# A change to a kernel

A Trainium2 kernel in Tile. Each change is traced through the code before it is run; then its result is given, and at the end why.

## The inputs

From the reference program:

~~~python
D_MODEL = 1024
BATCH = 1
SEQ = 2048
DEPTH = 1
DEC_BATCH = 1
DEC_SEQ = 512
PAST_LEN = 128
N_META = 16
GRID_W = 64
NA_HEADS = 8
NA_HEAD_DIM = 64
NA_WIDTH = NA_HEADS * NA_HEAD_DIM
NA_WIN_ROWS = 8
NA_WIN_COLS = 16
WA_Q_HEADS = 8
WA_KV_HEADS = 2
WA_HEAD_DIM = 64
WA_WIDTH = WA_Q_HEADS * WA_HEAD_DIM
WA_KV_WIDTH = WA_KV_HEADS * WA_HEAD_DIM
WINDOW = 128
BLOCK = 128
T5_BUCKETS = 32
T5_MAX_DIST = 128
RMS_EPS = 1e-6
NEG_INF = -1e30
IN_SIZES = (NA_WIDTH, NA_WIDTH, NA_WIDTH, NA_WIDTH,
            WA_WIDTH, WA_KV_WIDTH, WA_KV_WIDTH, WA_WIDTH,
            D_MODEL, D_MODEL)
IN_WIDTH = sum(IN_SIZES)
kernel_name = 'hybrid_na_window_gqa_encoder'
_drawn_inputs = setup_inputs
def setup_inputs(seed: int = 0) -> dict:
    key = jax.random.key(seed)
    ks = jax.random.split(key, 12)
    nrm = jax.random.normal
    return {
        'x_prompt': nrm(ks[0], (BATCH, SEQ, D_MODEL), jnp.float32),
        'x_sample': nrm(ks[1], (DEC_BATCH, DEC_SEQ, D_MODEL), jnp.float32),
        'meta_tokens': nrm(ks[2], (N_META, D_MODEL), jnp.float32),
        'norm_g': 1.0 + 0.05 * nrm(ks[3], (DEPTH, D_MODEL), jnp.float32),
        'w_in': nrm(ks[4], (DEPTH, D_MODEL, IN_WIDTH), jnp.float32) * D_MODEL ** -0.5,
        'na_rpb': 0.5 * nrm(ks[5], (DEPTH, NA_HEADS, 2 * NA_WIN_ROWS - 1, 2 * NA_WIN_COLS - 1), jnp.float32),
        'sink_logit': nrm(ks[6], (DEPTH, WA_Q_HEADS), jnp.float32),
        'w_proj_a': nrm(ks[7], (DEPTH, NA_WIDTH, D_MODEL), jnp.float32) * NA_WIDTH ** -0.5,
        'w_proj_b': nrm(ks[8], (DEPTH, WA_WIDTH, D_MODEL), jnp.float32) * WA_WIDTH ** -0.5,
        'w_out': nrm(ks[9], (DEPTH, D_MODEL, D_MODEL), jnp.float32) * D_MODEL ** -0.5,
        't5_bias': 0.5 * nrm(ks[10], (T5_BUCKETS, WA_Q_HEADS), jnp.float32),
        'final_g': 1.0 + 0.05 * nrm(ks[11], (D_MODEL,), jnp.float32),
    }
def setup_inputs(seed=0):
    import zlib
    import numpy as np
    out = dict(_drawn_inputs(seed))
    spreads = {}
    factors = {'meta_tokens': 3.479, 'norm_g': 8.0, 'na_rpb': 2.69, 'sink_logit': 8.0, 't5_bias': 3.852}
    for name, (base, spread) in spreads.items():
        noise = np.random.default_rng([zlib.crc32(name.encode()), seed]).standard_normal(out[name].shape)
        drawn = base * np.exp(spread * noise) if base else spread * noise
        out[name] = __import__('jax').numpy.asarray(drawn.astype(out[name].dtype))
    for name, factor in factors.items():
        out[name] = (out[name] * factor).astype(out[name].dtype)
    return out
~~~

## The kernel

This version passes the check below. Parts that the changes do not touch are left out, as marked.

~~~python
from contextlib import ExitStack, nullcontext
from itertools import chain, islice
import concourse.bass as bass
import concourse.tile as tile
from concourse import mybir
from concourse.masks import make_identity
from concourse._compat import with_exitstack
F32 = mybir.dt.float32
F32R = mybir.dt.float32r
I32 = mybir.dt.int32
AF = mybir.ActivationFunctionType
ALU = mybir.AluOpType
PSUM = bass.MemoryType.PSUM
DRAM = bass.MemoryType.DRAM
P = 128
D_MODEL = 1024
KT = D_MODEL // P
N_META = 16
GRID_W = 64
# ... lines 20 to 22 left out
WTOK = 512
# ... lines 24 to 26 left out
CG = ((0, 24), (8, 32), (24, 32), (40, 24))
META_COLS = (8, 24, 40)
# ... lines 29 to 66 left out
def encoder_block(ctx: ExitStack, tc: tile.TileContext, xT, x_end, w_in, w_pa, w_pb, w_o, norm_g, final_g,
# ... lines 68 to 70 left out
    dram = ctx.enter_context(tc.tile_pool(name="dram", bufs=1, space=DRAM))
# ... lines 72 to 74 left out
    qb_d = {(w, p): dt(f"qb{w}{p}", [P, 2, WTOK]) for w in range(NWIN) for p in range(4)}
    ka_d = [dt(f"ka{p}", [P, 2, TOK]) for p in range(4)]
    kam_d = [dt(f"kam{p}", [P, 2, GRID_W]) for p in range(4)]
    kb_d = dt("kb", [P, 2, 2, TOK])
    kbm_d = dt("kbm", [P, 2, 2, EXTRA])
    va_d = [dt(f"va{p}", [2, TOK // GRID_W * 8, 8, P]) for p in range(4)]
    va0_d = [dt(f"va0{p}", [2, P, 6, P]) for p in range(4)]
    vrow_d = [dt(f"vrow{p}", [8, 8, 2, P]) for p in range(4)]
    vb_d = dt("vb", [TOK, 2, P])
    vbm_d = dt("vbm", [N_META, 2, P])
    z_d = {(b, w, p): dt(f"z{b}{w}{p}", [P, WTOK]) for b in "ab" for w in range(NWIN) for p in range(4)}
# ... lines 86 to 104 stand in the diff
        return last_move[0]
    def mm3(ps, wh, wl, uh, ul, first, last):
        nc.tensor.matmul(ps, wh, uh, start=first, stop=False)
        nc.tensor.matmul(ps, wh, ul, start=False, stop=False)
        nc.tensor.matmul(ps, wl, uh, start=False, stop=last)
    def rsqrt(small, sq, m, nc_):
        ve, hv, r, t = (small.tile([P, 8], F32, tag=f"rs{i}", name=f"rs{i}")[:m, :nc_] for i in range(4))
        nc.vector.tensor_scalar(ve, sq, 1.0 / D_MODEL, EPS, ALU.mult, ALU.add)
        nc.vector.tensor_scalar(r.bitcast(I32), ve.bitcast(I32), 1, None, ALU.arith_shift_right)
        nc.vector.tensor_scalar(r.bitcast(I32), r.bitcast(I32), -1.0, float(0x5F3759DF), ALU.mult, ALU.add)
        nc.vector.tensor_scalar(hv, ve, -0.5, None, ALU.mult)
        for _ in range(3):
            if nc_ == 1:
                nc.vector.scalar_tensor_tensor(t, r, hv, r, ALU.mult, ALU.mult)
            else:
                nc.vector.tensor_mul(t, r, hv)
# ... lines 121 to 132 stand in the diff
                             ident[:m, None, :m].broadcast_to([m, nc_, m]),
                             r[:m, :, None].broadcast_to([m, nc_, m]))
    def spread(psum, tag, dg, m, nc_):
# ... lines 136 to 141 stand in the diff
    def fetch_w(src):
        raw = wpool.tile([P, KT * P], F32, tag="wraw", name="wraw")
        if len(src.shape) == 3:
            move(raw.rearrange("p (a f) -> p a f", a=2), src.rearrange("a p f -> p a f"))
        else:
            move(raw, src)
        return raw
    def split_part(h, l, r, eng=None):
        nc.scalar.copy(h, r)
        low[0] = (eng or lo_eng[0]).tensor_sub(l, r, f32(h)).ins
    def split_w(raw, engines=()):
        wt = wpool.tile([P, 2, KT * P], F32R, tag="wt", name="wt")
        for i, c in enumerate(range(0, KT * P, 4 * P)):
            split_part(wt[:, 0, c : c + 4 * P], wt[:, 1, c : c + 4 * P], raw[:, c : c + 4 * P], *engines[i : i + 1])
        return wt
    class Weights:
        def __init__(self, srcs):
# ... lines 159 to 161 left out
            self.split(0)
# ... lines 163 to 165 left out
        def split(self, i):
            if i < len(self.srcs):
                self.wt[i] = split_w(self.raw.pop(i))
        def next(self):
# ... lines 170 to 172 left out
            self.split(i + 1)
            return self.wt.pop(i)
    last = ExitStack()
    uxp = last.enter_context(tc.tile_pool(name="uxp", bufs=1, side="right"))
    ev = last.enter_context(tc.tile_pool(name="ev", bufs=4, side="right"))
    UW = WTOK + N_META
    PITCH = WTOK + GRID_W
    def split(out_h, out_l, src, scale=None):
        if scale is None:
            nc.scalar.copy(out_h, src)
            nc.vector.tensor_sub(out_l, src, f32(out_h))
        else:
            nc.scalar.mul(out_h, src, scale)
            nc.vector.scalar_tensor_tensor(out_l, src, scale, f32(out_h), ALU.mult, ALU.subtract)
    def project(wt, u, c0, n, pool, tag):
        ps = pool.tile([P, WTOK], F32, tag=tag, name="mm")
        for k in range(KT):
            s = slice(k * P, (k + 1) * P)
            mm3(ps[:, :n], wt[:, 0, s], wt[:, 1, s], u[0][:, k, c0 : c0 + n], u[1][:, k, c0 : c0 + n],
                k == 0, k == KT - 1)
# ... lines 193 to 200 left out
    def combine(dst, ps, other):
        if other is None:
            nc.scalar.copy(dst, ps)
        else:
            mark[0] = other[0](dst, ps, other[1]).ins
    def put_act(dst, func, ps, other):
        t = ev.tile([P, 2, WTOK], F32, tag="ev", name="eva")[:, 0, :]
# ... lines 208 to 211 left out
        if func == AF.Tanh:
            nc.scalar.activation(t, src, func, scale=0.5)
            nc.vector.tensor_scalar(t, t, 0.5, 0.5, ALU.mult, ALU.add)
# ... lines 215 to 220 left out
        for ps in project(wt, u, 0, WTOK, pool, tag):
# ... lines 222 to 225 left out
    up = sb.enter_context(tc.tile_pool(name="up", bufs=1))
    st = sb.enter_context(tc.tile_pool(name="st", bufs=2))
    ph.enter_context(tc.manual_schedule(engines={mybir.EngineType.PE, mybir.EngineType.SP}))
    ps_mm = ph.enter_context(tc.tile_pool(name="ps_mm", bufs=5, space=PSUM))
    ps_t = ph.enter_context(tc.tile_pool(name="ps_t", bufs=3, space=PSUM))
    def operand(i, shape, name):
        return (up if i < 5 else uxp).tile(shape, F32R, tag=f"u{i}", name=name)
    def prep_last(meta):
        w = NWIN - 1
        uh, ul = (operand(i, [P, KT, PITCH], f"u4{i}") for i in (5, 6))
        us[w] = (uh, ul, us[w][2] if w in us else uxp.tile([P, UW + N_META], F32, tag="rs4", name="rs4")[:, :UW])
        rs = us[w][2]
        for k in range(0, KT, 2):
            rows = xT[k * P : (k + 2) * P]
            xt = ev.tile([P, 2, WTOK], F32, tag="ev", name="xt")
            move(xt, rows[:, w * WTOK : (w + 1) * WTOK].rearrange("(k p) t -> p k t", p=P))
            if meta and k == 0:
                xm = st.tile([P, KT, N_META], F32, tag="xm", name="xm", bufs=1)
                move(xm, xT[:, TOK:].rearrange("(k p) t -> p k t", p=P))
            for j in range(2):
# ... lines 246 to 248 left out
                nc.vector.scalar_tensor_tensor(ul[:, k + j, :WTOK], xt[:, j, :], g, f32(h), ALU.mult, ALU.subtract)
            if meta:
                nc.scalar.activation(xt, xt, AF.Square)
                if k == 0:
                    nc.vector.tensor_add(rs[:, :WTOK], xt[:, 0, :], xt[:, 1, :])
                else:
                    for j in range(2):
                        nc.vector.tensor_add(rs[:, :WTOK], rs[:, :WTOK], xt[:, j, :])
        if not meta:
            return
        t = ev.tile([P, WTOK], F32, tag="t", name="xms", bufs=3)
        a, b = (t[:, i * P : (i + 1) * P].rearrange("p (k m) -> p k m", m=N_META) for i in range(2))
        nc.vector.tensor_mul(a, xm, ng[:, :, None].broadcast_to([P, KT, N_META]))
        mh, ml = uh[:, :, WTOK:UW], ul[:, :, WTOK:UW]
        nc.scalar.copy(mh, a)
        nc.vector.tensor_sub(ml, a, f32(mh))
        nc.scalar.activation(b, xm, AF.Square)
        for n in (4, 2):
            nc.vector.tensor_add(b[:, :n], b[:, :n], b[:, n : 2 * n])
        nc.vector.tensor_add(rs[:, WTOK:], b[:, 0], b[:, 1])
        yield
        sq = st.tile([P, 32], F32, tag="sq", name="sq", bufs=1)[:, :5]
        nc.vector.memset(sq, 1.0)
        v = ps_t.tile([P, WTOK], F32, tag="vt", name="fin_v")
        for c in range(4):
            nc.tensor.matmul(v[:, c : c + 1], rs[:, c * P : (c + 1) * P], ones[:, 0:1], start=True, stop=True)
        nc.tensor.matmul(v[:N_META, 4:5], rs[:, WTOK:], ones[:, 0:1], start=True, stop=True)
        nc.scalar.copy(sq[:, :4], v[:, :4])
        nc.scalar.copy(sq[:N_META, 4:5], v[:N_META, 4:5])
        r = rsqrt(uxp, sq, P, 5)
        dgs = [ev.tile([P, WTOK], F32, tag="t", name="rs_dg", bufs=3) for _ in range(2)]
        diagonal(dgs[0], r[:, :4], P)
        diagonal(dgs[1], r[:N_META, 4:5], N_META)
        yield
        for dg, c0, m, nc_ in (dgs[0], 0, P, 4), (dgs[1], WTOK, N_META, 1):
            nc.scalar.copy(rs[:, c0 : c0 + nc_ * m], spread(ps_t, "vt", dg, m, nc_)[:, : nc_ * m])
        yield
    b11, b12, b21, b22 = range(4)
    def scale(x, kk, j, rss):
        g = ng[:, kk + 4 * (j // 2) : kk + 4 * (j // 2) + 1]
        nc.vector.scalar_tensor_tensor(x, x, g, rss[j % 2], ALU.mult, ALU.mult)
    def part(ops, i, kk, src):
        h = ops[i][:, 0, kk, :]
        nc.scalar.copy(h, src)
# ... lines 293 to 303 left out
    def prep_first(sp, wa, loaded):
        sub = nc.vector.tensor_sub
        tts = sp.tile([P, 2, WTOK], F32, tag="tt", name="tt")
        rss = [sp.tile([P, WTOK], F32, tag=f"rs{i}", name=f"rsp{i}") for i in range(2)]
        xs = [st.tile([P, 4, WTOK], F32, tag="x0", name="x0", bufs=1)]
# ... lines 309 to 318 left out
        for i, eng in ((1, nc.gpsimd), (0, nc.vector)):
            for j in (i, 2 + i):
                for kk in (0, 2):
                    sq = ev.tile([P, 2, WTOK], F32, tag="ev", name="sq")
                    nc.scalar.activation(sq, xs[j][:, kk : kk + 2], AF.Square)
                    if j == i and kk == 0:
                        eng.tensor_add(rss[i], sq[:, 0, :], sq[:, 1, :])
                    else:
                        for y in range(2):
                            eng.tensor_add(rss[i], rss[i], sq[:, y, :])
        yield
        v = ps_t.tile([P, WTOK], F32, tag="vt", name="fin_v")
        for i in range(2):
            for c in range(4):
                nc.tensor.matmul(v[:, 4 * i + c : 4 * i + c + 1], rss[i][:, c * P : (c + 1) * P], ones[:, 0:1],
                                 start=True, stop=True)
        r = rsqrt(uxp, v[:, :8], P, 8)
        dgs = [ev.tile([P, WTOK], F32, tag="t", name="rs_dg", bufs=3) for _ in range(2)]
        for i in range(2):
            diagonal(dgs[i], r[:, 4 * i : 4 * i + 4], P)
        yield
        for i in range(2):
            nc.scalar.copy(rss[i], spread(ps_t, "vt", dgs[i], P, 4))
        yield
        ops = operands(wa)
        for kk in range(4):
            x = [t[:, kk] for t in xs]
            t1, t3, t2, t4 = x[b12], tts[:, 0, :], tts[:, 1, :], x[b21]
            with after_mark():
                scale(x[b12], kk, b12, rss)
                scale(x[b22], kk, b22, rss)
                sub(t3, x[b22], x[b12])
            yield
            with after_mark():
                scale(x[b11], kk, b11, rss)
# ... lines 354 to 356 left out
            yield
            with after_mark():
                sub(t2, x[b22], t1)
                part(ops, 3, kk, t1)
                scale(x[b21], kk, b21, rss)
            yield
            with after_mark():
                part(ops, 2, kk, t2)
                part(ops, 1, kk, x[b21])
                sub(t4, x[b21], t2)
            yield
        yield "last"
        last_operands(ops, ((5, xs[b21]), (6, xs[b22])))
    def prep_ahead(w):
        x0 = st.tile([P, 4, WTOK], F32, tag="x0", name="xa", bufs=1)
        x = x0[:, 2:4]
        for n in range(KT):
            k, i = n // 2 * 2, n % 2
            move(x, xT[k * P : (k + 2) * P, (w + i) * WTOK : (w + i + 1) * WTOK].rearrange("(k p) t -> p k t", p=P))
            yield
            acc = x0[:, i]
            nc.scalar.activation(x, x, AF.Square)
            if n < 2:
                nc.gpsimd.tensor_add(acc, x[:, 0, :], x[:, 1, :])
            else:
# ... lines 382 to 397 stand in the diff
                move(x0[:, 2 * half : 2 * half + 2],
# ... lines 399 to 409 stand in the diff
                scale(x[j], kk, j, rss)
            nc.vector.tensor_sub(tt[:, 0], x[b22], x[b12])
            nc.vector.tensor_sub(x[b12], x[b12], x[b11])
            nc.vector.tensor_sub(tt[:, 1], x[b22], x[b12])
            t4 = ev.tile([P, 2, WTOK], F32, tag="ev", name="t4")[:, 0]
            nc.vector.tensor_sub(t4, x[b21], tt[:, 1])
            yield
            move(pre_d[:, kk, 0:4], x0)
            move(pre_d[:, kk, 4:6], tt)
            move(pre_d[:, kk, 6], t4)
            yield
    def prep_end():
        t = st.tile([P, 4, WTOK], F32R, tag="x0", name="wos", bufs=1)
        for c in range(2):
            for k in range(KT):
# ... lines 425 to 432 left out
    def prep_second(sp, wa):
        ts = []
        def load(kk):
# ... lines 436 to 438 left out
            ts.append(t)
# ... lines 440 to 442 left out
        x3 = st.tile([P, 4, WTOK], F32, tag="x0", name="x0", bufs=1)
        yield
        ops = operands(wa)
        for kk in range(4):
            for i, j in (4, 3), (0, 0), (3, 1), (2, 4), (1, 2):
                with after_mark():
                    part(ops, i, kk, ts[kk][:, j])
# ... lines 450 to 460 left out
    def later(steps, fn, *args):
        queue.append([steps, fn, args])
    def tick():
# ... lines 464 to 467 left out
        for _, fn, args in due:
            fn(*args)
    def put_q(br, w, p, ps, other):
        src = ps
        if other is not None:
            src = ev.tile([P, WTOK], F32, tag="t", name="tq", bufs=3)
            combine(src, ps, other)
        e = ev.tile([P, 2, WTOK], F32R, tag="ev", name="evq")
# ... lines 476 to 480 left out
        split(hi, lo, src)
# ... lines 482 to 485 left out
    def put_k(br, w, p, src):
        e = ev.tile([P, 2, WTOK], F32R, tag="ev", name="evk")
        split(e[:, 0, :], e[:, 1, :], src, 0.125)
        ws = slice(w * WTOK, (w + 1) * WTOK)
# ... lines 490 to 494 left out
    km = st.tile([P, 2, GRID_W], F32R, tag="km", name="km", bufs=1)
    def put_k_meta(br, p, src):
        c0, n = (META_COLS[0], len(META_COLS)) if br == "a" else (0, 1)
        if p == 0:
            nc.vector.memset(f32(km), 0.0)
        hi, lo = (km[:, i, c0 : c0 + n * N_META].rearrange("p (n m) -> p n m", m=N_META) for i in range(2))
        split(hi, lo, src[:, None, :].broadcast_to([P, n, N_META]), 0.125)
# ... lines 502 to 506 left out
    def transposed(dst, src, nch, n):
        tp = ps_t.tile([P, WTOK], F32, tag="vt", name="vt")
        for c in range(nch):
            nc.tensor.transpose(tp[:n, c * P : (c + 1) * P], src[:, c * P : c * P + n], ident)
        tv = tp[:n, : nch * P].rearrange("p (c g f) -> p c g f", g=2, f=64)
        dv = dst[:n, :, :nch].rearrange("p g c (h f) -> p c g h f", h=2)
        split(dv[:, :, :, 0, :], dv[:, :, :, 1, :], tv)
    def put_v_blocks(br, w, p, t):
        e = ev.tile([P, 2, WTOK], F32R, tag="ev", name="evv").rearrange("p i t -> p (i t)")
        ev4 = e.rearrange("p (b i f) -> p b i f", i=2, f=32)
        h, l = ev4[:, :, 0], ev4[:, :, 1]
        for x in range(2) if br == "a" else ():
            c = slice(x * 256, (x + 1) * 256)
# ... lines 520 to 522 left out
        nc.scalar.copy(h, f32(l))
# ... lines 524 to 526 left out
    def store_v_blocks(br, w, p, e, q):
        rows, g, f0 = slice(32 * q, 32 * q + 32), q // 2, q % 2 * 32
        for x in range(2):
# ... lines 530 to 533 left out
            else:
                c0 = 64 * x + f0
# ... lines 536 to 539 left out
        vn = ev.tile([P, 2, 4, P], F32R, tag="ev", name="vn")
# ... lines 541 to 617 left out
    def alone(f, wt, held):
        w = NWIN - 1
        u = us[w]
        rs = u[2]
# ... lines 622 to 632 left out
        for c0, n in (0, 256), (256, 272):
# ... lines 634 to 675 left out
        yield dict(x1=x1, p6=x2[:, :, lo], p5=x2[:, :, hi], p7=x3,
                   p4=x4[:, :, lo], p3=x4[:, :, hi])
    def sides_first(raws, x1):
        ss = [t[:, i] for t in (ev.tile([P, 2, WTOK], F32, tag="ev", name="s") for _ in range(2)) for i in range(2)]
        steps = sides(raws, x1, ss, nc.vector, None)
# ... lines 681 to 686 left out
        for kk in range(4):
# ... lines 688 to 692 left out
    def bank(name):
        return ps_mm.tile([P, WTOK], F32, tag="mm", name=name)
# ... lines 695 to 707 left out
    def pairs(pp, wa, wb, fs, a, x, raw1, ahead, at, opening):
        u = us[wa]
        add = nc.vector.tensor_add
        tail = None
        def close(f1, f2, x, a, e, u2):
# ... lines 713 to 715 left out
            store(f1, wb, e, (add, u2))
        def step(j, place):
            if (j, place) in at:
                next(ahead)
        lag[0] = 2
        raws = [fetch_pair(pp, fs[1], raw1)]
        for j, (f1, f2) in enumerate(fs):
            end = j + 1 == len(fs)
            step(j, 0)
            pool = ev if end else pp[1]
# ... lines 726 to 729 left out
            if j + 2 < len(fs):
                raws.append(fetch_pair(pp, fs[j + 2]))
# ... lines 732 to 734 left out
            if end:
                opening()
                g, b = bank("pg"), bank("pb")
# ... lines 738 to 740 left out
            e = bank("pe")
            product(e, x["p5"], u[3], True)
            if not end:
                with tc.issue_after(copied[0]):
                    nxt = sides_next(pp, raws.pop(0))
# ... lines 746 to 748 left out
            if not end:
                store(f2, wb, e, (add, u3))
                tail = (f1, f2, x, a, e, u2)
                x = nxt
        def last_sum():
            add(u2, e, u2)
            store(f1, wb, b, (add, u2))
        return (lambda: store(f2, wb, e, (add, u3)), lambda: store(f2, wa, g, (add, u3)), last_sum)
    def beside(fs, raws, wts, own, wa, steps, at):
        held = [own, None if own is None else []]
# ... lines 759 to 761 left out
        at = list(at)
        q = 0
        for i, f in enumerate(fs):
            if i:
                wts.append(split_w(raws[i + 1]))
                if i + 3 < len(ws):
                    raws.append(fetch_w(w_in[ws[i + 3]]))
            for _ in alone(f, wts[i], held):
# ... lines 770 to 776 left out
                while at and at[0] <= q:
                    at.pop(0)
                    next(steps)
                tick()
        for r in steps:
# ... lines 782 to 785 left out
        a = begin(both[0][0], wa, wts[-1], us[wa], ev)
        with tc.issue_after(copied[0]):
            for _ in steps:
# ... lines 789 to 795 left out
    def start_w(fs):
# ... lines 797 to 799 left out
        raws.append(fetch_w(w_in[fs[1]]))
        raws.append(fetch_w(w_in[fs[2]]))
        yield
        wts.append(split_w(raws[1]))
        raws.append(fetch_w(w_in[fs[3]]))
        yield
    def pass_(wa, a, first, raw1, ahead, extra, opening):
        with ExitStack() as pp:
            pool = [pp.enter_context(tc.tile_pool(name=f"p{i}", bufs=1, reuse_waits="tile")) for i in range(3)]
            return pairs(pool, wa, wa + 1, both, a, first.send(pool[2]), raw1, ahead, extra, opening)
    w0 = start_w(firsts)
    raws, wts = next(w0)
    own = prep_last(True)
    next(own)
    with tc.tile_pool(name="sp", bufs=1, reuse_waits="tile") as sp:
        loaded = []
        steps = prep_first(sp, 0, loaded)
        next(w0)
        next(steps)
        next(w0)
        loaded.append(last_move[0])
# ... lines 821 to 827 stand in the diff
    raws, wts = opened
    next(w0)
    with tc.tile_pool(name="sp", bufs=1, reuse_waits="tile") as sp:
        steps = prep_second(sp, 2)
        next(steps)
        for fn in finals:
            fn()
        next(w0)
        begun = beside(rest, raws, wts, None, 2, steps, range(1, 25, 3))
    srcs = [w_in[f] for f in range(GA, 42)]
    for w in range(NWIN):
        srcs += [x[f : f + 2] for x in (w_pa, w_pb) for f in range(0, KT, 2)]
        if w < NWIN - 1:
            srcs += [w_o[f] for f in range(KT)]
# ... lines 842 to 846 left out
    finals = pass_(2, *begun, prep_end(), [(j + (i != 1), i) for j in range(2 * KT) for i in (1, 0, 2)], open_weights)
# ... lines 848 to 850 left out
    def scores_max(s, n, bias):
        nm = at.tile([P, 1], F32, tag="nm", name="nm", bufs=8)
        nc.vector.tensor_tensor_reduce(s[:, :n], s[:, :n], bias, -1.0, 3.0e38, ALU.add, ALU.min, nm)
        return nm
    def sums_of():
        return at.tile([P, 2], F32, tag="sm", name="sm", bufs=8)
    def exps(out, s, nm, sm):
        nc.scalar.activation(out, s, AF.Exp, bias=nm, scale=-1.0, accum_out=sm)
# ... lines 859 to 862 left out
    def normalise(out, pr, rd, on_act=False):
        if on_act:
            nc.scalar.mul(out, pr, rd)
        else:
            nc.vector.tensor_scalar(out, pr, rd, None, ALU.mult)
    def y_split(br, w, p, y32, eng=nc.gpsimd):
# ... lines 869 to 871 left out
        nc.scalar.copy(yh[:, p, :], y32)
        eng.tensor_sub(yl[:, p, :], y32, f32(yh[:, p, :]))
    turn = [0]
    def unit_a(w, p, h, g, sh):
# ... lines 876 to 880 left out
        c0, C = CG[g]
        n = R * C
        nb, kb = C // 8, R * 8
        hs = slice(64 * h, 64 * h + 64)
        qs = slice(g * P, (g + 1) * P)
        if g == 0 and h == 0:
            q = sh["q"] = ld.tile([P, 2, 2, WTOK], F32R, tag="q", name="q")
            move(q.rearrange("p h i t -> p h (i t)"), qa_d[w, p].rearrange("(h d) j x -> (d j) h x", h=2))
        if g == 0 and h == 1:
            z = sh["z"] = ld.tile([P, WTOK], F32, tag="z", name="z")
            move(z, z_d["a", w, p])
        if g == 0:
            kd = sh["kd"] = ld.tile([P, R, GRID_W], F32R, tag="kd", name="kd")
            move(kd[:, 1:, :].rearrange("p r c -> p (r c)"),
                 ka_d[p][hs].rearrange("d i t -> (d i) t")[:, t0 : t0 + nt])
            move(kd[:, 0, :], kam_d[p][hs].rearrange("d i t -> (d i) t"))
            v = sh["v"] = ld.tile([P, 8, P], F32R, tag="v", name="v", bufs=3)
# ... lines 898 to 903 left out
            b = sh["b"] = ld.tile([P, a_kind_width(2)], F32, tag="ba", name="ba")
            move(b[:, : a_kind_width(kind)], bias_a[kind][2 * p + h])
        q, kd, v, z, bias = (sh.get(x) for x in ("q", "kd", "v", "z", "b"))
        yield
        if g == 0 and h == 0:
            sh["y"] = at.tile([P, WTOK], F32, tag="y32", name="y32")
        y32 = sh["y"]
# ... lines 911 to 914 left out
        nc.tensor.matmul(sv, q[:, h, 0, qs], kd[:, :, c0 : c0 + C], start=True, stop=False)
        nc.tensor.matmul(sv, q[:, h, 1, qs], kd[:, :, c0 : c0 + C], start=False, stop=True)
# ... lines 917 to 923 left out
        if w == 0:
# ... lines 925 to 928 left out
            m0 = META_COLS[(0, 0, 1, 2)[g]] - c0
# ... lines 930 to 940 left out
        for i, (x, _) in enumerate(blocks):
# ... lines 942 to 947 left out
        if g == 1:
            sh["o"] = ps_o.tile([P, WTOK], F32, tag="o", name="oa")
# ... lines 950 to 969 left out
    def unit_b(w, gh, n, i, sh):
# ... lines 971 to 973 left out
        gs = slice(64 * gh, 64 * gh + 64)
# ... lines 975 to 977 left out
        qs = slice(n * P, (n + 1) * P)
        if n == 0 and i == 0:
            v = sh["v"] = ld.tile([P, (thi - tlo) // P, P], F32R, tag="v", name="vb", bufs=3)
            move(v, vb_d[tlo:thi, gh, :].rearrange("(b p) f -> p b f", p=P))
        if n == 0 and i == 0:
            q = sh["q"] = ld.tile([P, 2, 2, WTOK], F32R, tag="q", name="q")
            for j in range(2):
                move(q[:, j], qb_d[w, p + j].rearrange("(h d) i t -> (d i) h t", h=2))
            bt = sh["b"] = ld.tile([P, 2, 2, EXTRA + 3 * P + N_META], F32, tag="ba", name="bb")
# ... lines 987 to 989 left out
        if n == 0 and first:
            bt0 = sh["b0", i] = ld.tile([P, 2, EXTRA + 2 * P + N_META], F32, tag="b0", name="bb0")
            move(bt0[:, :, : EXTRA + 2 * P], bias_b0[p])
            move(bt0[:, 0, EXTRA + 2 * P :], bias_b0[p][:, 0, :N_META])
        if n == 2:
            z = sh["z", i] = ld.tile([P, WTOK], F32, tag="z", name="z")
            move(z, z_d["b", w, p])
        if i == 0:
            kt = sh["k"] = ld.tile([P, 2, EXTRA + 3 * P + N_META], F32R, tag="kd", name="kbt")
# ... lines 999 to 1002 left out
        kt, q, z = sh["k"], sh["q"][:, i], sh.get(("z", i))
        yield
        if n == 0:
            sh["y", i] = at.tile([P, WTOK], F32, tag="y32", name="y32")
        y32 = sh["y", i]
        bt = sh["b0", i] if first else sh["b"][:, i]
        prs = at.tile([P, 2 * HALF], F32, tag="pr", name="prs", bufs=3)
        cols = slice(HALF - ncol, HALF), slice(HALF, HALF + ncol)
# ... lines 1011 to 1014 left out
        for h in range(2):
# ... lines 1016 to 1018 left out
            ks = slice(N_META * (1 - h), N_META * (1 - h) + ncol)
            nc.tensor.matmul(s[:, :ncol], q[:, h, qs], kt[:, 0, ks], start=True, stop=False)
            nc.tensor.matmul(s[:, :ncol], q[:, h, qs], kt[:, 1, ks], start=False, stop=True)
            nm = scores_max(s, ncol, bt[:, h, ks])
# ... lines 1023 to 1028 left out
        slots = [("k", j) for j in range(nbk)] + [("m", 0)]
        parts = []
        c0 = 6 * ((2 * n + i) % 2)
        for half in range(0, len(slots), 2):
            tp = ps_p.tile([P, WTOK], F32, tag="tp", name="tp")
            part = slots[half : half + 2]
            nk = sum(1 for t, _ in part if t == "k")
            for m, (t, j) in enumerate(part):
                c = 2 * m * P
                if t == "k":
                    for h in range(2):
                        nc.tensor.transpose(tp[:, c + h * P : c + (h + 1) * P],
                                            prs[:, k0[h] + j * P : k0[h] + (j + 1) * P], ident)
                else:
                    nc.tensor.transpose(tp[: 2 * N_META, c : c + P], prs[:, HALF - N_META : HALF + N_META], ident)
            if nk:
                x = slice(c0 + 2 * half, c0 + 2 * half + 2 * nk)
                tb = tp[:, : nk * 2 * P].rearrange("p (b t) -> p b t", t=P)
                nc.scalar.copy(ph_[:, x], tb)
                nc.vector.tensor_sub(pl_[:, x], tb, f32(ph_[:, x]))
            for m, (t, j) in enumerate(part):
                c = slice(2 * m * P, 2 * (m + 1) * P)
                if t == "k":
                    x = slice(c0 + 2 * (half + m), c0 + 2 * (half + m) + 2)
                    parts.append((j, *(t[:, x].rearrange("p b t -> p (b t)") for t in (ph_, pl_))))
                else:
                    pm = pms[(2 * n + i) % 2]
                    tm = tp[:32, c.start : c.start + P]
                    nc.scalar.copy(pm[0:32], tm)
                    nc.vector.tensor_sub(pm[32:64], tm, f32(pm[0:32]))
                    nc.scalar.copy(pm[64:96], f32(pm[0:32]))
        yield
        o = ps_o.tile([P, WTOK], F32, tag="o", name="ob")
        for m, (j, hi, lo) in enumerate(parts):
            vb = sh["v"][:, (b0 - tlo) // P + j, :]
# ... lines 1064 to 1070 left out
        nc.scalar.copy(ol, o[64:128, : 2 * P])
        for h in range(2):
            hs = slice(64 * h, 64 * h + 64)
            nc.vector.tensor_add(y32[hs, qs], o[:64, h * P : (h + 1) * P], ol[:, h * P : (h + 1) * P])
        if n == 3:
            eng = nc.vector if w == NWIN - 1 and gh else nc.gpsimd
            eng.tensor_mul(y32, y32, z)
            y_split("b", w, p, y32, eng)
        yield
    pools = {}
    def last_gates():
        w = NWIN - 1
        for f in range(GA, 42):
            wt = weights.next()
# ... lines 1085 to 1092 stand in the diff
        move(t, src)
        return t
    def dense_pa(w):
        yh, yl = ys["a", w]
        for f in range(KT):
            if f % 2 == 0:
                wt = weights.next()
            sg = gated("sga", g_d["a", w, f])
            ps = ps_d.tile([P, WTOK], F32, tag="d", name="psa")
            for k in range(4):
                s = slice((4 * (f % 2) + k) * P, (4 * (f % 2) + k + 1) * P)
                mm3(ps, wt[:, 0, s], wt[:, 1, s], yh[:, k, :], yl[:, k, :], k == 0, k == 3)
                if k % 2:
                    yield
            ta = acc["t", w, f] = pools["m"].tile([P, WTOK], F32, tag=f"mh{f}", name="ta")
            nc.vector.tensor_mul(ta, ps, sg)
    def dense_pb(w):
        yh, yl = ys["b", w]
        acc["m", w] = []
        for f in range(KT):
            if f % 2 == 0:
                wt = weights.next()
            sg = gated("sgb", g_d["b", w, f])
            ps = ps_d.tile([P, WTOK], F32, tag="d", name="psb")
            for k in range(4):
                s = slice((4 * (f % 2) + k) * P, (4 * (f % 2) + k + 1) * P)
                mm3(ps, wt[:, 0, s], wt[:, 1, s], yh[:, k, :], yl[:, k, :], k == 0, k == 3)
                if k % 2:
                    yield
            nc.vector.tensor_mul(sg, ps, sg)
            nc.gpsimd.tensor_add(sg, sg, acc["t", w, f])
            mh, ml = (pools["m"].tile([P, WTOK], F32R, tag=f"m{i}{f}", name=f"m{i}") for i in "hl")
            acc["m", w].append((mh, ml))
            nc.scalar.copy(mh, sg)
            nc.gpsimd.tensor_sub(ml, sg, f32(mh))
    def dense_out(w, fs):
        if fs[0] == 0:
            acc["s", w] = pools["d"].tile([P, WTOK], F32, tag="ssq", name="ssq", bufs=1)
        ssq = acc["s", w]
        for f in fs:
            wt = weights.next()
            x = gated("xres", xT[f * P : (f + 1) * P, w * WTOK : (w + 1) * WTOK])
            ps = ps_d.tile([P, WTOK], F32, tag="d", name="pso")
            for k in range(KT):
                s = slice(k * P, (k + 1) * P)
                mm3(ps, wt[:, 0, s], wt[:, 1, s], *acc["m", w][k], k == 0, k == KT - 1)
                if k % 2:
                    yield
            hT = acc["h", w, f] = pools["m"].tile([P, WTOK], F32, tag="hT", name="hT", bufs=8)
            nc.vector.tensor_add(hT, ps, x)
            nc.scalar.activation(x, hT, AF.Square)
            nc.scalar.mul(hT, hT, fg[:, f : f + 1])
            if f == 0:
                nc.gpsimd.tensor_copy(ssq, x)
# ... lines 1147 to 1158 stand in the diff
            hT = acc["h", w, f]
            with tc.issue_after(low[0]):
                nc.gpsimd.tensor_mul(hT, hT, rbs)
            dst = outT_s if w == 0 else outT_p
            c0 = 0 if w == 0 else (w - 1) * WTOK
            move(dst[f * P : (f + 1) * P, c0 : c0 + WTOK], hT)
            yield
    def finish_end():
        w = NWIN - 1
        tl = ctx.enter_context(tc.tile_pool(name="tl", bufs=1, reuse_waits="tile"))
        halves = [[tl.tile([P, KT, WTOK], F32R, tag=f"wo{i}{c}", name=f"wo{i}") for i in "hl"] for c in range(2)]
        wo = [(c, i, slice(k, k + 4)) for c in range(2) for k in (0, 4) for i in range(2)]
        fr = tl.tile([P, D_MODEL], F32, tag="fr", name="fr")
        hs = [tl.tile([P, D_MODEL], F32, tag=f"h{b}", name="h") for b in range(4)]
        small = pools["d"].tile([P, WTOK], F32, tag="rbs", name="sqe", bufs=1)
        banks = [0]
        def bank(name):
            pool, tag = (ps_d, "d") if banks[0] % 4 > 1 else (ps_s, "s")
            banks[0] += 1
            return pool.tile([P, WTOK], F32, tag=tag, name=name)
        def load(n):
            for _ in range(n):
                c, i, ks = wo.pop(0)
                move(halves[c][i][:, ks], wo_d[c][:, i, ks])
        yh, yl = ys["b", w]
        ms = []
        for f0 in range(0, KT, 2):
            wt = weights.next()
            pss, sgs = [bank("psb") for _ in range(2)], []
            for k0 in (0, 2):
                for i, ps in enumerate(pss):
                    f = f0 + i
                    if k0 == 0:
                        sgs.append((pools["d"].tile([P, WTOK], F32, tag="sg", name="sgb", bufs=3) if f < 3 else
                                    tl.tile([P, WTOK], F32, tag="sg", name="sgb", bufs=3)))
                        move(sgs[i], g_d["b", w, f])
                    for k in (k0, k0 + 1):
                        s = slice((4 * i + k) * P, (4 * i + k + 1) * P)
                        mm3(ps, wt[:, 0, s], wt[:, 1, s], yh[:, k, :], yl[:, k, :], k == 0, k == 3)
                    if k0:
                        sg = sgs[i]
                        nc.vector.tensor_mul(sg, ps, sg)
                        nc.vector.tensor_add(sg, sg, acc["t", w, f])
                        mh, ml = (pools["m"].tile([P, WTOK], F32R, tag=f"m{x}{f}", name=f"m{x}") for x in "hl")
                        ms.append((mh, ml))
                        nc.scalar.copy(mh, sg)
                        nc.vector.tensor_sub(ml, sg, f32(mh))
                load(1)
# ... lines 1207 to 1220 stand in the diff
        for c in range(2):
# ... lines 1222 to 1238 stand in the diff
                move(out_e[ts, cs], h[:, cs])
    def with_fill(main, fill):
        for _ in main:
            yield
            next(fill, None)
        for _ in fill:
            yield
    def phases(w, br):
        if br == "a":
            if w == 0:
                yield from islice(gates, GATES_A)
            else:
                yield from dense_pb(w - 1)
                yield from dense_out(w - 1, range(0, 4))
        elif w == 0:
            yield from gates
            open_dense()
            yield from dense_pa(0)
# ... lines 1257 to 1263 stand in the diff
    gates = last_gates()
    COUNT = {("a", 0): GATES_A, ("b", 0): 80 - GATES_0 - GATES_A - HELD, ("b", NWIN - 1): 30}
    units = []
    for w in range(NWIN):
        for p in range(4):
            sh = {}
            units += [("a", w, unit_a(w, p, h, g, sh), 1) for h in range(2) for g in range(4)]
        for gh in range(2):
            sh = {}
            units += [("b", w, unit_b(w, gh, n, i, sh), 2) for n in range(4) for i in range(2)]
    yp = ctx.enter_context(tc.tile_pool(name="yp", bufs=1, reuse_waits="tile"))
    attn = ExitStack()
    ld = attn.enter_context(tc.tile_pool(name="ld", bufs=2, reuse_waits="tile"))
    at = attn.enter_context(tc.tile_pool(name="at", bufs=2, reuse_waits="tile"))
# ... lines 1278 to 1284 left out
    ps_s = ctx.enter_context(tc.tile_pool(name="ps_s", bufs=2, space=PSUM))
    ps_p = ctx.enter_context(tc.tile_pool(name="ps_p", bufs=3, space=PSUM))
    ps_o = ctx.enter_context(tc.tile_pool(name="ps_o", bufs=1, space=PSUM))
    ps_d = ctx.enter_context(tc.tile_pool(name="ps_d", bufs=2, space=PSUM))
# ... lines 1289 to 1292 left out
    with tc.manual_schedule(engines={E.PE}):
# ... lines 1294 to 1302 left out
        for _ in islice(gates, GATES_0 - 4):
# ... lines 1304 to 1306 left out
        for _ in islice(gates, 4):
# ... lines 1308 to 1313 left out
        for i in range(N):
            br, w, _, weight = units[i]
# ... lines 1316 to 1335 left out
        for _ in dense:
# ... lines 1337 to 1343 left out
def _layout(x_prompt, x_sample, meta_tokens, norm_g, w_in, na_rpb, sink_logit, w_proj_a, w_proj_b, w_out,
# ... lines 1345 to 1357 left out
    out["norm_g"] = a["norm_g"][0].reshape(KT, P).T
    out["final_g"] = a["final_g"].reshape(KT, P).T
# ... lines 1360 to 1363 left out
    for kind, w in enumerate((0, 1, 2, 4)):
        rows, i0, k0, kr = a_window(w)
        i = i0 + d
        rs = np.clip(i - 4, 0, rows - 8)
        krow = k0 + np.arange(kr)
        row_ok = (krow[None] >= rs[:, None]) & (krow[None] < rs[:, None] + 8)
        ri = np.clip(krow[None] - i[:, None] + 7, 0, 14)
        pieces = []
        for g in (0, 1, 3):
            c0, C = CG[g]
            j = 16 * g + j16
            cs = np.clip(j - 8, 0, GRID_W - 16)
            kc = c0 + np.arange(C)
# ... lines 1377 to 1394 left out
    kk = np.arange(3 * P)
# ... lines 1396 to 1406 left out
def kernel(**inputs):
# ... lines 1408 to 1415 left out
    for name in _INS:
        a = laid[name]
        arrays[f"in_{name}_dram"] = a
        args.append(nc.dram_tensor(f"in_{name}_dram", a.shape, _mybir.dt.from_np(a.dtype), kind="ExternalInput").ap())
    for i, (shape, dtype) in enumerate(_OUTS):
        t = _mybir.dt.from_np(_np.dtype(dtype))
        args.append(nc.dram_tensor(f"out_{i}_dram", shape, t, kind="ExternalOutput").ap())
# ... lines 1423 to 1427 left out
~~~

## The check

Each version is built for the chip and then run in the instruction-level simulator with its race detector on. The run must end, and the outputs must be finite and agree with the reference within bounds. A version can fail by a data race, a semaphore race, a deadlock, NaN or inf, wrong values, a read of memory that it has not written, or a refusal by the build. The simulator fills memory that was never written with NaN and refuses most reads of bytes that still belong to an earlier tile. Tile gives a tile its slot at its first write; tiles of one tag take their slots in the order in which the code first writes them, while other ready work may be reordered; a deadlock over slots is found when the kernel is built.

## Change 1, to the kernel above

~~~diff
--- before.py
+++ after.py
@@ -86,19 +86,20 @@
     pre_d = dt("pre", [P, 4, 7, WTOK])
     wo_d = [dt(f"wo{c}", [P, 2, KT, WTOK]) for c in range(2)]
     g_d = {(b, w, f): dt(f"g{b}{w}{f}", [P, WTOK]) for b in "ab" for w in range(NWIN) for f in range(KT)}
+    def f32(ap):
+        return ap.bitcast(F32)
     const = ctx.enter_context(tc.tile_pool(name="const", bufs=1))
     ident = const.tile([P, P], F32, name="ident")
     make_identity(nc, ident)
-    ones = const.tile([P, P], F32, name="ones")
-    nc.vector.memset(ones, 1.0)
+    ones_r = const.tile([P, P], F32R, name="ones")
+    nc.vector.tensor_scalar(ones_r, ident, 0.0, 1.0, ALU.mult, ALU.add)
+    ones = f32(ones_r)
     warm = const.tile([P, 1], F32, name="warm")
     nc.scalar.activation(warm, ones[:, 0:1], AF.Silu)
     ng = const.tile([P, KT], F32, name="ng")
     nc.scalar.dma_start(ng, norm_g)
     fg = const.tile([P, KT], F32, name="fg")
     nc.scalar.dma_start(fg, final_g)
-    def f32(ap):
-        return ap.bitcast(F32)
     last_move = [None]
     def move(out, in_):
         last_move[0] = nc.sync.dma_start(*(f32(a) if a.dtype == F32R else a for a in (out, in_)))
@@ -121,12 +122,6 @@
                 nc.vector.tensor_mul(t, t, r)
             nc.vector.scalar_tensor_tensor(r, t, 1.5, r, ALU.add, ALU.mult)
         return r
-    def sums(ssq, c0, m, nc_, psum, tag):
-        v = psum.tile([P, WTOK], F32, tag=tag, name="fin_v")
-        for c in range(nc_):
-            nc.tensor.matmul(v[:m, c : c + 1], ssq[:, c0 + c * m : c0 + (c + 1) * m], ones[:, 0:1],
-                             start=True, stop=True)
-        return v[:m, :nc_]
     def diagonal(dg, r, m):
         nc_ = r.shape[1]
         nc.vector.tensor_mul(dg[:m, : nc_ * m].rearrange("p (c n) -> p c n", n=m),
@@ -136,6 +131,26 @@
         rb = psum.tile([P, WTOK], F32, tag=tag, name="rs_rb")
         for c in range(nc_):
             nc.tensor.matmul(rb[:, c * P : c * P + m], ones[:m, :], dg[:m, c * m : c * m + m], start=True, stop=True)
+        return rb
+    def sums_parts(small, h, l, psum, tag):
+        v = psum.tile([P, WTOK], F32, tag=tag, name="fin_v")
+        nc.tensor.matmul(v, ones_r, h, start=True, stop=False)
+        nc.tensor.matmul(v, ones_r, l, start=False, stop=True)
+        sq = small.tile([P, 8], F32, tag="rq0", name="rq")[:, :4]
+        for c in range(4):
+            piece = v[:, c * P : (c + 1) * P]
+            nc.vector.tensor_tensor_reduce(piece, piece, ident, 1.0, 0.0, ALU.mult, ALU.add, sq[:, c : c + 1])
+        return sq
+    def diagonal_parts(small, dh, dl, r):
+        rh, rl = (small.tile([P, 8], F32R, tag=f"rq{i}", name="rq")[:, :4] for i in (1, 2))
+        nc.scalar.copy(rh, r)
+        nc.vector.tensor_sub(rl, r, f32(rh))
+        diagonal(dh, f32(rh), P)
+        diagonal(dl, f32(rl), P)
+    def spread_parts(psum, tag, dh, dl):
+        rb = psum.tile([P, WTOK], F32, tag=tag, name="rs_rb")
+        nc.tensor.matmul(rb, ones_r, dh, start=True, stop=False)
+        nc.tensor.matmul(rb, ones_r, dl, start=False, stop=True)
         return rb
     wpool = ctx.enter_context(tc.tile_pool(name="wpool", bufs=2))
     lo_eng, low = [nc.vector], [None]
@@ -382,16 +397,21 @@
                 for j in range(2):
                     nc.gpsimd.tensor_add(acc, acc, x[:, j, :])
             yield
-        v = ps_t.tile([P, WTOK], F32, tag="vt", name="fin_v")
+        parts = []
         for i in range(2):
-            for c in range(4):
-                nc.tensor.matmul(v[:, 4 * i + c : 4 * i + c + 1], x0[:, i, c * P : (c + 1) * P], ones[:, 0:1],
-                                 start=True, stop=True)
-        r = rsqrt(uxp, v[:, :8], P, 8)
-        dgs = [ev.tile([P, WTOK], F32, tag="t", name="rs_dg", bufs=3) for _ in range(2)]
+            e = ev.tile([P, 2, WTOK], F32R, tag="ev", name="xq")
+            split(e[:, 0, :], e[:, 1, :], x0[:, i])
+            parts.append((e[:, 0, :], e[:, 1, :]))
+        yield
+        dg = st.tile([P, 4, WTOK], F32R, tag="x0", name="rs_dg", bufs=1)
         for i in range(2):
-            diagonal(dgs[i], r[:, 4 * i : 4 * i + 4], P)
-        yield
+            r = rsqrt(uxp, sums_parts(uxp, *parts[i], ps_t, "vt"), P, 4)
+            diagonal_parts(uxp, dg[:, i], dg[:, 2 + i], r)
+        yield
+        rss = []
+        for i in range(2):
+            rss.append(ev.tile([P, WTOK], F32, tag="t", name=f"rsa{i}", bufs=3))
+            nc.scalar.copy(rss[i], spread_parts(ps_t, "vt", dg[:, i], dg[:, 2 + i]))
         for kk in range(4):
             x0 = st.tile([P, 4, WTOK], F32, tag="x0", name="xa", bufs=1)
             for half in range(2):
@@ -399,11 +419,6 @@
                      xT[(kk + 4 * half) * P : (kk + 4 * half + 1) * P, w * WTOK : (w + 2) * WTOK]
                      .rearrange("p (i t) -> p i t", t=WTOK))
             yield
-            if kk == 0:
-                rss = []
-                for i in range(2):
-                    rss.append(ev.tile([P, WTOK], F32, tag="t", name=f"rsa{i}", bufs=3))
-                    nc.scalar.copy(rss[i], spread(ps_t, "vt", dgs[i], P, 4))
             x = [x0[:, j] for j in range(4)]
             tt = ev.tile([P, 2, WTOK], F32, tag="ev", name="tt")
             for j in range(4):
@@ -821,7 +836,7 @@
         next(steps)
         zero_rows()
         begun = beside(firsts, raws, wts, (own, (9, 14)), 0, steps, [2, 20, 27, *(28 + 27 * i // 10 for i in range(16))])
-    steps = [(0, 1), *((n, i) for n in range(1, KT) for i in (0, 1)), (KT, 0), (9, 0), (9, 1),
+    steps = [(0, 1), *((n, i) for n in range(1, KT) for i in (0, 1)), (KT, 0), (KT, 1), (KT, 2), (9, 1),
              *((j, i) for j in range(10, 18) for i in ((0, 2) if j % 2 == 0 else (1,)))]
     w0, opened = start_w(rest), []
     finals = pass_(0, *begun, prep_ahead(2), dict(zip(steps[:-1], steps[:-1])), lambda: opened.extend(next(w0)))
@@ -1085,8 +1100,8 @@
             yield from gate(w, f, wt, us[w], ps_d, "d")
     def open_dense():
         last.close()
-        pools["m"] = ctx.enter_context(tc.tile_pool(name="mp", bufs=1, side="right", reuse_waits="tile"))
-        pools["d"] = ctx.enter_context(tc.tile_pool(name="dn", bufs=2, side="right", reuse_waits="tile"))
+        for i, name, bufs in ("d", "dn", 2), ("m", "mp", 1):
+            pools[i] = ctx.enter_context(tc.tile_pool(name=name, bufs=bufs, side="right", reuse_waits="tile"))
     acc = {}
     def gated(name, src):
         t = pools["d"].tile([P, WTOK], F32, tag="sg", name=name, bufs=3)
@@ -1147,12 +1162,17 @@
             else:
                 nc.gpsimd.tensor_add(ssq, ssq, x)
     def dense_fin(w):
-        r = rsqrt(pools["d"], sums(acc["s", w], 0, P, 4, ps_d, "d"), P, 4)
-        dg = pools["d"].tile([P, WTOK], F32, tag="rbs", name="rs_dg", bufs=1)
-        diagonal(dg, r, P)
+        small, ssq = pools["d"], acc["s", w]
+        sh = small.tile([P, WTOK], F32R, tag="rbs", name="ssh", bufs=1)
+        sl = small.tile([P, WTOK], F32R, tag="sg", name="ssl", bufs=3)
+        split(sh, sl, ssq)
+        yield
+        r = rsqrt(small, sums_parts(small, sh, sl, ps_d, "d"), P, 4)
+        dh, dl = (small.tile([P, WTOK], F32R, tag=t, name="rs_dg", bufs=1) for t in ("rbs", "ssq"))
+        diagonal_parts(small, dh, dl, r)
         for _ in range(5):
             yield
-        rb = spread(ps_d, "d", dg, P, 4)
+        rb = spread_parts(ps_d, "d", dh, dl)
         rbs = pools["d"].tile([P, WTOK], F32, tag="rbs", name="rbs", bufs=1)
         nc.scalar.copy(rbs, rb)
         for f in range(KT):
@@ -1207,14 +1227,17 @@
         move(fr, final_row)
         for b in range(4):
             move(hs[b], x_end[b * P : (b + 1) * P])
-        def out(ps, b, c, ks):
+        def out(ps, b, c, ks, x=slice(0, WTOK)):
             wh, wl = halves[c]
             ts = slice(b * P, (b + 1) * P)
             for k in ks:
                 mh, ml = ms[k]
-                nc.tensor.matmul(ps, mh[:, ts], wh[:, k, :], start=k == 0, stop=False)
-                nc.tensor.matmul(ps, mh[:, ts], wl[:, k, :], start=False, stop=False)
-                nc.tensor.matmul(ps, ml[:, ts], wh[:, k, :], start=False, stop=k == KT - 1)
+                nc.tensor.matmul(ps, mh[:, ts], wh[:, k, x], start=k == 0, stop=False)
+                nc.tensor.matmul(ps, mh[:, ts], wl[:, k, x], start=False, stop=False)
+                nc.tensor.matmul(ps, ml[:, ts], wh[:, k, x], start=False, stop=k == KT - 1)
+        def residual(ps, h, sq):
+            nc.vector.tensor_add(h, h, ps)
+            nc.scalar.activation(ps, h, AF.Square, accum_out=sq)
         begun = [bank("pse") for _ in range(2)]
         for b in range(2):
             out(begun[b], b, 0, range(KT - 2))
@@ -1222,17 +1245,26 @@
             cs = slice(c * WTOK, (c + 1) * WTOK)
             for b in range(4):
                 ts = slice(b * P, (b + 1) * P)
-                h, sq = hs[b], small[:, 4 * b : 4 * b + 3]
+                h, sq = hs[b], small[:, 4 * b : 4 * b + 4]
                 ahead = bool(begun)
-                ps = begun.pop(0) if ahead else bank("pse")
-                out(ps, b, c, range(KT - 2 if ahead else 0, KT))
-                nc.vector.tensor_add(h[:, cs], h[:, cs], ps)
-                nc.scalar.activation(ps, h[:, cs], AF.Square, accum_out=sq[:, c : c + 1])
+                if (b, c) == (3, 1):
+                    for i in range(2):
+                        x = slice(i * 2 * P, (i + 1) * 2 * P)
+                        ps = bank("pse")[:, : 2 * P]
+                        out(ps, b, c, range(KT), x)
+                        residual(ps, h[:, WTOK + x.start : WTOK + x.stop], sq[:, 1 + 2 * i : 2 + 2 * i])
+                        if i == 0:
+                            nc.vector.tensor_add(sq[:, 0:1], sq[:, 0:1], sq[:, 1:2])
+                    sq = sq[:, 0:4:3]
+                else:
+                    ps = begun.pop(0) if ahead else bank("pse")
+                    out(ps, b, c, range(KT - 2 if ahead else 0, KT))
+                    residual(ps, h[:, cs], sq[:, c : c + 1])
                 if c == 0:
                     nc.vector.tensor_mul(h[:, cs], h[:, cs], fr[:, cs])
                     continue
-                nc.vector.tensor_add(sq[:, 2:3], sq[:, 0:1], sq[:, 1:2])
-                r = rsqrt(pools["d"], sq[:, 2:3], P, 1)
+                nc.vector.tensor_add(sq[:, 0:1], sq[:, 0:1], sq[:, 1:2])
+                r = rsqrt(pools["d"], sq[:, 0:1], P, 1)
                 nc.scalar.mul(h[:, :WTOK], h[:, :WTOK], r)
                 move(out_e[ts, :WTOK], h[:, :WTOK])
                 nc.vector.scalar_tensor_tensor(h[:, cs], h[:, cs], r, fr[:, cs], ALU.mult, ALU.mult)
@@ -1257,7 +1289,7 @@
         else:
             yield from dense_out(w - 1, range(4, 8))
             pa = dense_pa(w)
-            yield from islice(pa, 3)
+            yield from islice(pa, 2)
             yield from with_fill(pa, dense_fin(w - 1))
     GATES_0, GATES_A, HELD = 8, 40, 5
     LAST = 4
~~~

### Trace

1. Hunks in order.
   - Constants: `f32` moves up; `ones_r` is a [128,128] F32R tile written by `tensor_scalar` from `ident`; `ones` becomes its F32 view.
   - Helpers: `sums` goes; `sums_parts`, `diagonal_parts`, `spread_parts` come, with tags `rq0`, `rq1`, `rq2` ([P,8], 32 bytes each per slot).
   - `prep_ahead`: two `ev` tiles "xq", a `dg` tile in tag `x0`, two `rsqrt` calls, an earlier `rss`, one more yield.
   - `steps`: `(KT,0),(KT,1),(KT,2),(9,1)` replaces `(KT,0),(9,0),(9,1)`.
   - `open_dense`: pool "dn" opens before "mp".
   - `dense_fin`: `sh` in `rbs`, `sl` in `sg`, `dh`/`dl` in `rbs`/`ssq`.
   - `finish_end`: four `small` columns per block, the last product in two 256-column banks.
   - `phases`: `islice(pa, 2)`.

2. Constants. `make_identity(nc, ident)` stands before the `tensor_scalar`, and ident·0+1 = 1.0 everywhere. `warm` reads `ones[:, 0:1]` afterwards. Remaining users, `ones[:m, :]` and `ones[:, 0:1]`, index an F32 access pattern paired with F32 operands. `f32` is now defined above its first use.

3. Arithmetic of `sums_parts`. With all-ones weights, `v[p, t]` is the sum over partitions of h+l at token t, for every p. The output is [128,512] F32, exactly one 2 KiB bank; `start=True` on the first matmul and False on the second makes one group. `tensor_tensor_reduce(piece, piece, ident, 1.0, 0.0, mult, add, sq[:, c:c+1])` keeps only t = c·128+p, which is the token layout that `rsqrt` had before. The argument order matches `scores_max`: scale, initial value, two ops, output. There is one PSUM input and one SBUF input, and the output is 4-byte. The Trainium skill's PSUM page allows VectorE only one PSUM tensor input; the second here is `ident`, in SBUF.

4. Arithmetic of the spread. `rh` rounds r and `rl` is the remainder. `diagonal(dh, f32(rh), P)` writes [128, 4·128] into an F32R operand; `dg[:, i]` of [P,4,512] is [P,512], as needed. `spread_parts` sums the one non-zero row per column and returns rh+rl on every partition, again in one bank. Both matmuls have F32R on both sides, each written by a compute instruction with an F32R output.

5. Does the step list still match the yields? The n loop gives 8·2 = 16. The added section gives 2, the kk loop 4·3 = 12: 30. The list has 1 + 14 + 4 + 12 = 31 entries, and `steps[:-1]` leaves 30. The earlier version had 16+1+12 = 29 against 30−1 = 29. So call 16, at (8,0), is the last accumulation; 17 the splits; 18 sums and diagonals; 19, at (9,1), spread plus loads for kk=0; 20, at (10,0), first arithmetic. Call 30 performs the last `move(pre_d...)`. Nothing is skipped.

6. Tag `x0`, one slot. The accumulators `x0[:, 0]` and `x0[:, 1]` are read last by the two `split` calls at call 17; `dg` is first written at call 18. `dg` is read last by the matmuls at call 19, and those stand before `x0 = st.tile(...)` for kk=0. So each new holder follows the old holder's last reader in program order. The SP load waits on PE matmuls that precede it, giving no cycle.

7. Could tag `ev` (four slots) run out? The two "xq" tiles live from call 17 to call 18, which issues the matmuls that release them. At kk steps `tt` and `t4` already hold two slots over a similar interval, (10,0) to (10,2). That leaves two for the stores. Bodies of some store helpers are left out, so an exact peak cannot be formed. Tag `t` holds two `rss`, where formerly it held two `rs_dg` tiles, leaving one slot as before.

8. One-slot tags in `uxp`. For i=0, `rsqrt` and `diagonal_parts` finish reading `rs*` and `rq*` before i=1 writes the next ones. Tag `vt` has three banks; each sums tile is released by its reduces and each spread tile by `nc.scalar.copy(rss[i], ...)`.

9. `dense_fin`. `sh` and `sl` are written, then a yield, then their matmuls. `dh` takes `rbs` after `sh`'s matmul; `dl` takes `ssq` after `split` has read `ssq`; `rbs` itself comes after the `spread_parts` that reads `dh`. The next `ssq` tile belongs to a later `dense_out`. Tag `sg` has three slots: when `sl` is written, f=1's gate is live, totalling two; f=0's `tensor_mul` comes before f=1's load. Tag `d` has two banks: one open `psa` plus the sums tile, and later one `psa` plus the spread tile.

10. Counts in `phases`. `dense_pa` yields 16 times; 2 then 14. `dense_fin` yields 1+5+8 = 14. Formerly 3+13 with 5+8 = 13. The totals remain 16 + 16, so the schedule of steps keeps its length.

11. `open_dense`. Both pools open after `last.close()` with `reuse_waits="tile"`, and the swap changes addresses. `gates` is exhausted just before, so the last reads of `us[w]` precede. Space grows by three 32-byte slots in `uxp` and six in "dn", 96 and 192 bytes; the total cannot be formed from the printed lines.

12. `finish_end`. Bank numbering: eight `psb` use 0–7, `begun` 8–9, c=0 b=2,3 use 10–11, c=1 b=0..2 use 12–14, and the halves use 15 (`ps_d`) and 16 (`ps_s`). They are distinct banks, so neither `start` clears the other's bits. Halves cover columns 512–767 and 768–1023 of `h`. For b=3, column 0 holds the c=0 square sum, half 0 goes to column 1 and is added to 0, half 1 goes to column 3. `sq[:, 0:4:3]` picks columns 0 and 3, and the common add yields the full sum. Other blocks add column 1 to 0. The largest column is 15 of 512.

13. Removed `sums`: its printed caller, `dense_fin`, is rewritten, and `spread` remains for `prep_last` and `prep_first`.

14. Weighing. No fault follows from the printed lines. The riskiest access is the reuse of `rbs`, `ssq` and `x0` as diagonal operands, closed by `sums_parts` and `split` reading the old tiles before the new ones are written. The remaining doubt lies in unseen space totals and slot pressure in `ev`. The forecast is that the version will pass.

Verdict before the run: it passes the check (chance of passing: 85 in 100).

### Result

The version passed the check.

## Why change 1 passed

A near version deadlocked:

~~~text
DeadlockException: Deadlock detected!
Tile rs4_3043 (needed by I-3044, InstCustomDveAnt from kernel.py::142) is waiting for a slot of tag 'rs4' (without tag= or offset=, a tile's tag is its name) of pool 'uxp' (bufs=1); all of that tag's slots are held by rs4_293.
Tile s3_3252 (needed by I-3270, InstTensorTensor from kernel.py::686) is waiting for a slot of tag 's' of pool 'p0' (bufs=3); all of that tag's slots are held by s0_3249, s1_3250, s2_3251.
Tile xa_3215 (needed by I-3216, InstDMACopy from kernel.py::105) is waiting for a slot of tag 'x0' of pool 'st' (bufs=1); all of that tag's slots are held by xa_1702.
[cut]
~~~

From that version to this one (the hunks that bear on the fault; 8 others are left out):

~~~diff
--- before.py
+++ after.py
@@ -137,5 +137,5 @@
         nc.tensor.matmul(v, ones_r, h, start=True, stop=False)
         nc.tensor.matmul(v, ones_r, l, start=False, stop=True)
-        sq = small.tile([P, 8], F32, tag="rs4", name="rs4")[:, :4]
+        sq = small.tile([P, 8], F32, tag="rq0", name="rq")[:, :4]
         for c in range(4):
             piece = v[:, c * P : (c + 1) * P]
~~~

The place where the near version broke is the small tile in `sums_parts`, because `small` is `uxp` when `prep_ahead` calls it. `uxp` already holds a one-slot tag "rs4": `prep_last` allocates `uxp.tile([P, UW + N_META], F32, tag="rs4", name="rs4")`, keeps it as `us[w][2]`, and `alone` picks it up again with `rs = u[2]`.

The near version asked for `small.tile([P, 8], F32, tag="rs4", name="rs4")`. The message says rs4_3043, needed by an InstCustomDveAnt, waits for tag 'rs4' of `uxp` (bufs=1), held by rs4_293. By the line numbers of the hunk, line 142 is the `tensor_tensor_reduce`, the first writer of `sq`; rs4_293 is likely the kept tile of `prep_last`, the only other tile of that tag in the printed code. Its release depends on later readers, while the reduce in front of them cannot start.

The waits for 's' and for 'x0' (held by xa_1702) are likely consequences: `rsqrt`, the diagonals and the spread all need that sum.

This version gives the tile `tag="rq0"`, which nothing else in the printed code uses. The deciding rule, that tiles of one tag share its `bufs` slots, comes from the message.

The eight other hunks are not printed, and the message is cut, so what they change cannot be judged here.

On a chip. No chip run of this version is shown, and a pass in the simulator leaves that open.

The trace in hindsight. The recount agrees: 30 yields against 31 list entries less one, 2 + 14 of `dense_pa`, 14 of `dense_fin`, banks 15 and 16 for the two halves, and column 15 as the largest.

Step 8 was the place to settle the matter, but it passed over the point: it treated `rs*` and `rq*` as tiles renewed for each i and did not mention that `uxp` also holds the long-lived "rs4". The tag separation that keeps this version right was therefore not named, and step 14 called the `rbs`, `ssq` and `x0` reuse the riskiest.

Steps 7 and 11 rested on left-out lines; the pass settles the `ev` pressure and the space total for the build.

To carry over. When a helper that takes a pool as argument allocates new tiles, check each tag it uses against every tag already held in each pool passed to it, above all one-slot tags whose tile is kept for later readers.
